# A change to a kernel

A Trainium2 kernel in raw Bass. Each change is traced through the code before it is run; then its result is given, and at the end why.

## The inputs

From the reference program:

~~~python
D_MODEL = 1024
BATCH = 1
SEQ = 512
DEPTH = 1
DEC_BATCH = 8
DEC_SEQ = 4
PAST_LEN = 512
PAGE_SIZE = 128
HEAD_DIM = 64
ATTN_PATTERNS = ((128, 1), (512, 4), (2048, 16))
N_ATTN_GROUPS = len(ATTN_PATTERNS)
HEADS_PER_GROUP = 4
N_HEADS = N_ATTN_GROUPS * HEADS_PER_GROUP
ATTN_WIDTH = N_HEADS * HEAD_DIM
ATTN_MIX_WIDTH = HEADS_PER_GROUP * HEAD_DIM
ROT_DIM = HEAD_DIM // 4
ROPE_THETA = 500000.0
CONV_CH = D_MODEL // 2
CONV_WIDTH = 31
N_BRANCHES = 2
IN_WIDTH = 3 * ATTN_WIDTH + 2 * CONV_CH + N_BRANCHES * D_MODEL
N_EXPERT_GROUPS = 4
EXPERTS_PER_GROUP = 8
N_EXPERTS = N_EXPERT_GROUPS * EXPERTS_PER_GROUP
TOP_K = 2
D_EXPERT = D_MODEL // 2
MOE_BLOCK = 128
DN_ALPHA = (2 * DEPTH) ** 0.25
DN_BETA = (8 * DEPTH) ** -0.25
LN_EPS = 1e-5
SCALE = HEAD_DIM ** -0.5
NEG_INF = -1e30
kernel_name = "dilated_conv_hier_moe_decoder_step"
~~~

The reference program's inputs, by name, type and shape:

~~~text
x_prompt: float32 [1, 512, 1024]
x_sample: float32 [8, 4, 1024]
cache_kv_w128: float32 [1, 8, 128, 2, 4, 64]
cache_kv_w512: float32 [1, 8, 512, 2, 4, 64]
cache_kv_w2048: float32 [1, 8, 512, 2, 4, 64]
state_conv: float32 [1, 8, 30, 512]
w_in: float32 [1, 1024, 5376]
b_in: float32 [1, 5376]
w_dw: float32 [1, 31, 512]
b_dw: float32 [1, 512]
conv_ln_g: float32 [1, 512]
conv_ln_b: float32 [1, 512]
w_conv_out: float32 [1, 512, 1024]
b_conv_out: float32 [1, 1024]
w_attn_out: float32 [1, 256, 1024]
w_o: float32 [1, 1024, 1024]
ln1_g: float32 [1, 1024]
ln1_b: float32 [1, 1024]
w_router_group: float32 [1, 1024, 4]
b_router_group: float32 [1, 4]
w_router_expert: float32 [1, 1024, 32]
b_router_expert: float32 [1, 32]
w_expert_gate: float32 [1, 32, 1024, 512]
w_expert_up: float32 [1, 32, 1024, 512]
w_expert_down: float32 [1, 32, 512, 1024]
ln2_g: float32 [1, 1024]
ln2_b: float32 [1, 1024]
~~~

## The kernel

This version passes the check below. Parts that the changes do not touch are left out, as marked.

~~~python
from contextlib import ExitStack
import numpy as np
import concourse.bass as bass
from concourse import mybir
from concourse.alu_op_type import AluOpType as ALU
F32 = mybir.dt.float32
F32R = mybir.dt.float32r
BF16 = mybir.dt.bfloat16
I32 = mybir.dt.int32
ACT = mybir.ActivationFunctionType
AX_X = mybir.AxisListType.X
P = 128
D = 1024
KD = D // P
SEQ, NB, NT = 512, 8, 4
NS = NB * NT
N = SEQ + NS
HALF = N // 2
# ... lines 19 to 25 left out
HEADS, HD = 4, 64
WIN = (128, 512, 2048)
PAST = 512
ALPHA = 2 ** 0.25
EPS = 1e-5
SCALE = HD ** -0.5
NEG = -1e30
NGRP, NPER = 4, 8
NE = NGRP * NPER
FE = 512
KF = FE // P
BLK = 96
OVER = (2 * N) // BLK
NBLK = NE + OVER
LEVELS = (N - 1) // BLK
SLOTS = 2
CHUNK = 2048
OOB = 1 << 20
TILES = [(t * P, min(P, N - t * P)) for t in range((N + P - 1) // P)]
NTT = len(TILES)
SKEYS = 3 * P + 3 * NS
PKEYS = SEQ + 2 * P
def constants():
    half = HD // 8
# ... lines 50 to 62 left out
    before = np.triu(np.ones((P, P), np.float32), 1)
# ... lines 64 to 78 left out
    token = np.zeros((P, 2, NTT), np.float32)
# ... lines 80 to 89 left out
def build(nc, a, o):
# ... lines 91 to 102 left out
    with ExitStack() as ctx:
        def sb(name, cols, dt=F32, parts=P):
# ... lines 105 to 107 left out
        with nc.sbuf_tensor("region_a", [P, 12288], F32) as ea, nc.sbuf_tensor("region_b", [P, 12288], F32) as eb, nc.sbuf_tensor("z_conv_gates", [P, (MT - V0 - 6) * N], F32) as z2, \
# ... lines 109 to 118 left out
        gidx, rowgate_t = sb("token_rows", NBLK, I32), sb("row_gates", NBLK)
# ... lines 120 to 122 left out
        ps = ctx.enter_context(nc.psum_tensor("ps", [P, 8, 512], F32))
        eye, rot, before = ci[:, 0:P], ci[:, P:2 * P], ci[:, 2 * P:3 * P]
        iota_r = ci[:, 3 * P:3 * P + BLK]
        iota_b = ci[:, 3 * P + BLK:3 * P + BLK + NBLK]
        iota_e = ci[:, 3 * P + BLK + NBLK:3 * P + BLK + NBLK + NE]
        token = ci[:, 3 * P + BLK + NBLK + NE:].rearrange("p (k t) -> p k t", k=2)
# ... lines 129 to 144 left out
        wo = eb[:, 0:KD * D].rearrange("p (k n) -> p k n", k=KD)
# ... lines 146 to 148 left out
        wo_hi = ea_split[:, 0:KD * D].rearrange("p (k n) -> p k n", k=KD)
        wo_lo = eb_split[:, 0:KD * D].rearrange("p (k n) -> p k n", k=KD)
# ... lines 151 to 155 left out
        wco = xt_t[:, 0:CT * D].rearrange("p (k n) -> p k n", k=CT)
# ... lines 157 to 168 left out
        onesb = sb("ones_count", P, BF16)[:, :]
        beforeb = sb("before_count", P, BF16)[:, :]
# ... lines 171 to 179 left out
        wrv = sc[:, 2 * D:2 * D + KD * 36].rearrange("p (k n) -> p k n", k=KD)
        br = sb("b_router", 36)[:, :]
        hrow = z2[:, 0:2048].rearrange("p (s d) -> p s d", s=2)
        xrow = vt_t[:, 0:2 * D].rearrange("p (s d) -> p s d", s=2)
        g1row, b1row = sc[:, 0:D], sc[:, D:2 * D]
        hcol = xt_t[:, 3 * D:4 * D].rearrange("p (k n) -> p k n", k=KD)
        def ln_cols(first, width=1):
            return [small[:, 18 * q + first:18 * q + first + width] for q in range(2)]
        stats, mv, var_e, sd, rs, nmr = ln_cols(0, 12), ln_cols(12, 2), ln_cols(14), ln_cols(15), ln_cols(16), ln_cols(17)
        logits = sb("logits", NTT * 36)
        lg = logits[:, :].rearrange("p (t c) -> p t c", c=36)
        gates = sb("gate_weights", NTT * 2)
        gw = gates[:, :].rearrange("p (k t) -> p k t", k=2)
        mb = sb("choices", NTT * NE, BF16)[:, :].rearrange("p (t e) -> p t e", e=NE)
        at_col = [0]
        def route(*dims):
            n, c = int(np.prod(dims)), at_col[0]
            at_col[0] += n
            names = "abc"[:len(dims)]
            v = vt_t[:, c:c + n]
# ... lines 200 to 215 stand in the diff
            keep_col[0] += n
            names = "abc"[:len(dims)]
            v = wa_t[:, c:c + n]
            return v if len(dims) == 1 else v.rearrange(f"p ({' '.join(names)}) -> p {' '.join(names)}",
                                                        **{names[i]: dims[i] for i in range(1, len(dims))})
        oh, prod, ohg = keep(2, NTT, NE), keep(2, NTT, NE), keep(2, NTT, NE)
        rk, ok, qk, pen = (keep(2, NTT) for _ in range(4))
        cnt, nov, ovst, ovend, ovf = keep(NE), keep(NE), keep(NE), keep(2, NE), keep(OVER + 1)
        ov_le, ohb = keep(OVER, NE), keep(NK, 2, OVER)
        tab_ov = keep(2, OVER)
        ohr_ov = at_t[:, 0:NK * BLK].rearrange("p (i r) -> p i r", r=BLK)
# ... lines 227 to 231 left out
        xg = [xt_t[0:BLK, s * D:(s + 1) * D] for s in range(SLOTS)]
        yo = [vt_t[0:BLK, s * D:(s + 1) * D] for s in range(SLOTS)]
        ecols = [[sc_split[:, s * 1536 + h * 768:s * 1536 + (h + 1) * 768].rearrange("p (k c) -> p k c", k=KD) for h in range(2)]
                 for s in range(SLOTS)]
        act_g, hid = xt_t[0:BLK, 2 * D:2 * D + FE], xt_t[0:BLK, 2 * D + FE:3 * D]
        hcols = [xt_split[:, 3 * D + h * 384:3 * D + (h + 1) * 384].rearrange("p (k c) -> p k c", k=KF) for h in range(2)]
# ... lines 238 to 256 left out
        dve_chain, pool_steps, sp_steps = sem("dve_chain"), sem("pool_steps"), sem("sp_steps")
# ... lines 258 to 276 left out
        xrow_loaded = [sem(f"xrow_loaded{s}") for s in range(2)]
        rows1_loaded, wr_loaded = sem("rows1_loaded"), sem("wr_loaded")
        y_ps, y_used, hvar, hsd, hdone = (
            sem(x) for x in ("y_ps", "y_used", "hvar", "hsd", "hdone"))
        h_stored = [sem(f"h_stored{s}") for s in range(2)]
        ht_ps, ht_sb, lg_ps, lg_sb = sem("ht_ps"), sem("ht_sb"), sem("lg_ps"), sem("lg_sb")
        rmax, rexp, mset, cnt_ps, sel_set, idx_ps, idx_set = (
            sem(x) for x in ("rmax", "rexp", "mset", "cnt_ps", "sel_set", "idx_ps", "idx_set"))
# ... lines 285 to 321 left out
        def _(sp_e):
            def store_rows():
# ... lines 324 to 333 left out
                for g, dst in enumerate((kv0s, kv1s, kv2s)):
                    w = dst.shape[2]
                    for t in range(NT):
                        sp_e.dma_start(dst[0, :, w - NT + t].rearrange("b two h e -> b (two h e)"),
                                       skv[t:NS:NT, g].rearrange("p two c -> p (two c)")).then_inc(stored, 16)
            def load_x(h):
                half = slice(4 * h * N, 4 * (h + 1) * N)
                sp_e.dma_start(xt_t[:, half], a["x_columns"][:, half]).then_inc(x_loaded[h], 16)
            def load_pair(j, pair):
                sp_e.dma_start(wring[:, j % 2].rearrange("p k n -> p (k n)"), w_pairs[pair]).then_inc(win_loaded[j % 2], 16)
            def copy_batch(b):
                for g, dst in enumerate((kv0s, kv1s, kv2s)):
                    w = caches[g].shape[1]
                    keep = dst.shape[2] - NT
                    src = caches[g][bass.ds(b, 1), w - keep:w].rearrange("o s two h e -> (o s two h e)").rearrange("(c f) -> c f", c=32)
                    sp_e.dma_start(dst[0, bass.ds(b, 1), 0:keep].rearrange("o s two h e -> (o s two h e)").rearrange("(c f) -> c f", c=32), src).then_inc(copied, 16)
# ... lines 350 to 385 left out
            load_gu(0, "u", GU_PLACE["u"][0])
            for t in range(NTT):
                c0, n = TILES[t]
                if t == 0:
                    sp_e.dma_start(g1row, a["ln1_g"][0].partition_broadcast(P)).then_inc(rows1_loaded, 16)
                    sp_e.dma_start(b1row, a["ln1_b"][0].partition_broadcast(P)).then_inc(rows1_loaded, 16)
                    sp_e.dma_start(wrv[:, :, 0:4], a["w_router_group"][0].rearrange("(k p) n -> p k n", p=P)).then_inc(wr_loaded, 16)
                    sp_e.dma_start(wrv[:, :, 4:36], a["w_router_expert"][0].rearrange("(k p) n -> p k n", p=P)).then_inc(wr_loaded, 16)
                if t >= 2:
# ... lines 395 to 401 stand in the diff
            load_down(1, DN_PLACE[1])
            sp_e.wait_ge(g_ps, 1)
            load_gu(2, "g", GU_PLACE["g"][0])
            sp_e.wait_ge(u_ps2, 1)
            load_gu(2, "u", GU_PLACE["u"][0])
            def turn(e, odd):
                sp_e.wait_ge(g_ps, e - 1)
                load_gu(e, "g", GU_PLACE["g"][odd])
                sp_e.wait_ge(dn_ps, e - 2)
# ... lines 411 to 422 left out
            sp_e.wait_ge(idx_set, 1)
# ... lines 424 to 426 left out
            with sp_e.If(count > 0):
                with sp_e.Fori(0, count) as i:
                    e = sp_e.value_load(over_i[0:1, bass.ds(i, 1)], min_val=0, max_val=NE - 1)
                    for n, src in enumerate((wg_d, wu_d)):
# ... lines 431 to 436 left out
            for t, (c0, n) in enumerate(TILES):
                sp_e.dma_start(fh[t][0:n], y_dram[c0:c0 + n]).then_inc(fin_loaded[t], 16)
            for t, (c0, n) in enumerate(TILES):
# ... lines 440 to 444 left out
        def _(pe):
            def project(n, s, c, whole=True):
                pe.wait_ge(tile_free, n + 1)
                for half in range(2):
                    cols = slice(half * HALF, (half + 1) * HALF)
                    out, tile = ps[:, 2 * c + half, 0:HALF], slice(c * P, (c + 1) * P)
                    for k in range(KD):
                        if whole:
                            last = pe.matmul(out, wring[:, s, k, tile], xt[:, k, cols], start=k == 0, stop=k == KD - 1)
                            continue
                        pe.matmul(out, w_hi[:, s, k, tile], x_hi[:, k, cols], start=k == 0, stop=False)
                        pe.matmul(out, w_hi[:, s, k, tile], x_lo[:, k, cols], start=False, stop=False)
                        last = pe.matmul(out, w_lo[:, s, k, tile], x_hi[:, k, cols], start=False, stop=k == KD - 1)
# ... lines 458 to 476 left out
            def gate_quarter(q):
                u = q // 2
                t, half, j = u // 2, u % 2, 13 + u // 4
# ... lines 480 to 529 left out
            def cached_keys(i):
# ... lines 531 to 535 left out
                for tile in range(6):
                    g = (0, 1, 1, 1, 1, 2)[tile]
                    q = qbd[:, 2 * g + hp, b * NT:(b + 1) * NT, :].rearrange("p t j -> p (t j)")
                    c0 = g * P + hp * 64 + b * 8
                    if g == 1:
                        t = tile - 1
                        q, c0, w = q[:, 2 * t:2 * t + 2], c0 + 2 * t, 2
# ... lines 543 to 659 left out
            pe.wait_ge(wco_loaded, 16)
            pe.wait_ge(wa_loaded, 16)
            for m in range(KD):
                s = 4 * (m % 2)
                if m >= 2:
                    pe.wait_ge(br_used, m - 1)
                for half in range(2):
                    cols = slice(half * HALF, (half + 1) * HALF)
                    for k in range(CT):
                        pe.matmul(ps[:, s + half, 0:HALF], wco[:, k, m * P:(m + 1) * P], acc[:, k, cols], start=k == 0, stop=k == CT - 1)
# ... lines 670 to 694 stand in the diff
                        pe.matmul(out, ga_hi[:, k, c0:c0 + n], wo_lo[:, k, cols], start=False, stop=False)
                        last = pe.matmul(out, ga_lo[:, k, c0:c0 + n], wo_hi[:, k, cols], start=False, stop=k == KD - 1)
                return last
            pe.wait_ge(br_used, KD - 1)
            for k in range(KD - 2):
                if k % 2 == 0:
                    pe.wait_ge(w_split, SPLIT + k // 2 + 1)
                pe.wait_ge(x_split, 2 + k + 1)
                for t in range(2):
                    rows_out(t, [k])
            pe.wait_ge(w_split, SPLIT + 4)
# ... lines 706 to 736 stand in the diff
            last.then_inc(idx_ps, 1)
            def turn_rows(src):
                for k in range(KD):
                    last = pe.transpose(ps[:, k // 4, (k % 4) * P:(k % 4) * P + BLK], src[:, k:D:KD], eye[0:BLK, 0:BLK])
                return last
            def columns(e, s, rounds):
                pe.wait_ge(gathered[s], 16 * rounds)
                turn_rows(xg[s]).then_inc(xgt_ps, 1)
            def rows_of(e, s, w, bank, done, between):
# ... lines 746 to 756 left out
                last.then_inc(done, 1)
# ... lines 758 to 762 left out
            def down(e, s, place, high, between):
# ... lines 764 to 768 left out
                for c in range(2):
# ... lines 770 to 772 left out
                    for k in range(2 * c, 2 * c + 2):
                        for half in range(2):
                            out, cols = ps[0:BLK, 6 + half, :], slice(half * 512, (half + 1) * 512)
                            pe.matmul(out, hh[:, k, :], hi[:, k, cols], start=k == 0, stop=False)
                            pe.matmul(out, hh[:, k, :], lo[:, k, cols], start=False, stop=False)
                            last = pe.matmul(out, hl[:, k, :], hi[:, k, cols], start=False, stop=k == KF - 1)
# ... lines 779 to 787 left out
            pe.wait_ge(idx_set, 1)
# ... lines 789 to 804 left out
            last.then_inc(idx_ps, 1)
# ... lines 806 to 826 left out
        def _(ac):
            ac.dma_start(colb[:, :], a["columns"]).then_inc(columns_loaded, 16)
            ac.sem_inc(tile_free, 2)
            for h in range(2):
                ac.wait_ge(x_loaded[h], 16)
                ac.copy(x_hi[:, 4 * h:4 * h + 4, :], xt[:, 4 * h:4 * h + 4, :]).then_inc(x_high, 1)
# ... lines 833 to 836 left out
            ac.dma_start(br[:, 0:4], a["b_router_group"][0].partition_broadcast(P)).then_inc(br_loaded, 16)
            ac.dma_start(br[:, 4:36], a["b_router_expert"][0].partition_broadcast(P)).then_inc(br_loaded, 16)
# ... lines 839 to 843 left out
            def high(s, c, first_use):
# ... lines 845 to 847 left out
                ac.copy(w_hi[:, s, :, tile], wring[:, s, :, tile]).then_inc(w_high, 1)
# ... lines 849 to 864 left out
            def gate_unit(u):
                t, half = divmod(u, 2)
# ... lines 867 to 869 left out
            def conv_rows(_):
                ac.wait_ge(u_ps, 1)
                ac.copy(urow_p[0:PAD, :], ps[0:PAD, 6, :])
                ac.copy(urow_s[0:NS, :], ps[0:NS, 7, :]).then_inc(u_sb, 1)
            def key_rows(m):
# ... lines 875 to 877 left out
                g, c0 = m // 2, (m % 2) * 2
                if m < 2:
                    ac.copy(krow[0:32, m % 2], ps[0:32, 6 + m % 2, :].rearrange("p (r c) -> p r c", r=4)).then_inc(k_sb, 1)
                    dst = kv0p[0, 0].rearrange("(p r) two h e -> p r two (h e)", r=4)[:, :, 0, c0 * HD:c0 * HD + P]
                    src = krow[0:32, m % 2]
                else:
                    ac.copy(krow[:, m % 2], ps[:, 6 + m % 2, :].rearrange("p (r c) -> p r c", r=4)).then_inc(k_sb, 1)
# ... lines 885 to 904 left out
            def conv_silu(_):
# ... lines 906 to 908 left out
            def attend(i):
# ... lines 910 to 913 left out
                if 1 <= i <= 16:
# ... lines 915 to 918 left out
                    ac.copy(prt[:, j % 2, 3:6, :], ps[:, 5, 0:3 * P].rearrange("p (m k) -> p m k", m=3)).then_inc(pt_act, 1)
# ... lines 920 to 932 left out
            for j in range(4):
                ac.copy(wo_hi[:, 2 * j:2 * j + 2, :], wo[:, 2 * j:2 * j + 2, :]).then_inc(w_high, 1)
            for m in range(KD):
                ac.wait_ge(merged, m + 1)
                ac.copy(ga_hi[:, m, :], ga[:, m, :]).then_inc(x_high, 1)
            def columns_out(t):
                c1, n1 = TILES[t]
                ac.wait_ge(ht_ps, t + 1)
                if t >= 1:
                    ac.wait_ge(lg_ps, t)
                ac.copy(hcol[:, :, 0:n1], ps[:, 4:6, :].rearrange("p b (k c) -> p (b k) c", k=4)[:, :, 0:n1]).then_inc(ht_sb, 1)
            def root(t):
                n = TILES[t][1]
                ac.wait_ge(hvar, t + 1)
                ac.activation(sd[t % 2][0:n], var_e[t % 2][0:n], ACT.Sqrt).then_inc(hsd, 1)
            root(0)
            root(1)
            columns_out(0)
            columns_out(1)
            for t in range(2, NTT):
                root(t)
                columns_out(t)
            def split_high(w, e, c, place, rounds, done):
                if c == 0:
                    ac.wait_ge(raw_loaded[place], 16 * rounds)
                    if done is not None:
# ... lines 959 to 965 stand in the diff
                for c in range(2):
                    split_high(w, 0, c, GU_PLACE[w][0], 1, None)
            ac.wait_ge(rmax, 1)
# ... lines 969 to 978 stand in the diff
            def hidden_high(e, place=hcols):
                ac.wait_ge(hid_ps_set, e + 1)
                ac.copy(place[0], hid_ps).then_inc(ht_high, 1)
            def rows_back(e, s, rounds):
                ac.wait_ge(dn_ps, e + 1)
                if rounds is not None:
                    ac.wait_ge(scattered[s], 16 * rounds)
                col = slice(e, e + 1) if isinstance(e, int) else bass.ds(e, 1)
                ac.activation(yo[s].rearrange("p (h n) -> p h n", h=2), ps[0:BLK, 6:8, :], ACT.Identity, scale=rowgate[:, col]).then_inc(yo_sb, 1)
# ... lines 988 to 1023 left out
            for c in range(2):
                if c == 0:
                    ac.wait_ge(raw_loaded[DN_PLACE[1]], 16 * (NE // 2))
                part = slice(c * CHUNK, (c + 1) * CHUNK)
                ac.copy(high_part["g"][:, part], raw[DN_PLACE[1]][:, part]).then_inc(high_set["d"], 1)
# ... lines 1029 to 1031 left out
            ac.wait_ge(idx_set, 1)
# ... lines 1033 to 1042 left out
            for t, (c0, n) in enumerate(TILES):
                ac.wait_ge(hvar, NTT + t + 1)
                ac.activation(sd[t % 2][0:n], var_e[t % 2][0:n], ACT.Sqrt).then_inc(hsd, 1)
        @block.vector
        def _(ve):
            chain = [0]
            def link(ins):
                chain[0] += 1
                ins.then_inc(dve_chain, 1)
                ve.wait_ge(dve_chain, chain[0])
            for h in range(2):
                ve.wait_ge(x_high, h + 1)
                ve.tensor_tensor(x_lo[:, 4 * h:4 * h + 4, :], xt[:, 4 * h:4 * h + 4, :], x_hi[:, 4 * h:4 * h + 4, :].bitcast(F32),
                                 ALU.subtract).then_inc(x_split, 1)
# ... lines 1057 to 1077 left out
            for c, dst, win in conv_parts():
                ve.tensor_scalar(dst, win(0), wdw_c[:, c:c + 1], bdw_c[:, c:c + 1], ALU.mult, ALU.add).then_inc(conv_step, 1)
            with ve.Fori(1, TAPS) as k:
                for j, (c, dst, win) in enumerate(conv_parts()):
                    ve.wait_ge(conv_step, 8 * k + j - 7)
                    ve.scalar_tensor_tensor(dst, win(k), wdw_c[:, bass.ds(k * CT + c, 1)], dst, ALU.mult, ALU.add).then_inc(conv_step, 1)
# ... lines 1084 to 1086 left out
            def rotate(m):
# ... lines 1088 to 1090 left out
                ve.tensor_tensor(v2(rtmp[:, m % 2, :]), ps[:, 2 + 2 * (m % 2):4 + 2 * (m % 2), 0:HALF], v2(sin), ALU.mult).then_inc(rot_used, 1)
                link(ve.tensor_tensor(zqkv[:, m, :], zqkv[:, m, :], cos, ALU.mult))
                ve.wait_ge(rot_used, m + 1)
                ve.tensor_tensor(zqkv[:, m, :], zqkv[:, m, :], rtmp[:, m % 2, :], ALU.add).then_inc(rotated, 1)
# ... lines 1095 to 1107 left out
            def sample_turn(_):
# ... lines 1109 to 1111 left out
                ve.tensor_scalar(nmx_s, nmx_s, -SCALE, None, ALU.mult).then_inc(smax, 1)
                ve.wait_ge(sprob, 1)
                link(ve.reciprocal(rinv_s, l_s))
                ve.tensor_scalar(sp, sp, rinv_s, None, ALU.mult).then_inc(spn, 1)
# ... lines 1116 to 1127 left out
            def conv_mean(_):
# ... lines 1129 to 1131 left out
                for half, q0, q1 in ((0, 0, HALF // 4), (1, HALF // 4, P)):
                    n = 4 * (q1 - q0)
                    for c in range(CT):
                        ve.tensor_tensor(by_time[:, c, q0:q1, :], acc[:, c, 4 * q0:4 * q1].rearrange("p (q r) -> p q r", r=4),
                                         ps[:, 2 + half, 0:n].rearrange("p (q r) -> p q r", r=4), ALU.subtract).then_inc(cen_sb, 1)
                ve.tensor_tensor(cen[:, :, SEQ:N], acc[:, :, SEQ:N], ps[:, 3, HALF - NS:HALF].unsqueeze(1).broadcast_to([P, CT, NS]),
                                 ALU.subtract).then_inc(cen_sb, 1)
            def conv_var(_):
                ve.wait_ge(var_ps, 1)
                ve.tensor_scalar(rstd_c, rstd_c, EPS, None, ALU.add).then_inc(veps, 1)
            def conv_root(_):
# ... lines 1143 to 1145 left out
                ve.tensor_tensor(cen.rearrange("p c (h n) -> p c h n", h=2), cen.rearrange("p c (h n) -> p c h n", h=2),
                                 rstd_c.unsqueeze(1).broadcast_to([P, CT, 2, HALF]), ALU.mult).then_inc(cnorm, 1)
            def mask_max(i):
# ... lines 1149 to 1156 left out
                link(ve.tensor_tensor_reduce(prob[:, s, 0:SEQ], sv[:, 0:SEQ], pmask[:, r * SEQ:(r + 1) * SEQ], 1.0, -3e38,
                                             ALU.add, ALU.max, pmx[:, 0:1]))
                link(ve.tensor_tensor_reduce(prob[:, s, SEQ:PKEYS], sv[:, SEQ:PKEYS], pmask[:, 4 * SEQ:4 * SEQ + 2 * P], 1.0, pmx[:, 0:1],
                                             ALU.add, ALU.max, pmx[:, 1:2]))
                ve.tensor_scalar(nmx_p[:, i:i + 1], pmx[:, 1:2], -SCALE, None, ALU.mult).then_inc(pmax, 1)
            def normalise(i):
                ve.wait_ge(pexp, i + 1)
                link(ve.reciprocal(rinv[:, i % 4:i % 4 + 1], l_p[:, i:i + 1]))
                ve.tensor_scalar(prob[:, i % 2, :], prob[:, i % 2, :], rinv[:, i % 4:i % 4 + 1], None, ALU.mult).then_inc(pnorm, 1)
            def columns(q):
                ve.wait_ge(pv_ps, 4 * q + 4)
                for hh in range(2):
                    rows = slice(64 * hh, 64 * hh + 64)
# ... lines 1170 to 1187 left out
            for kind, i, _ in steps:
# ... lines 1189 to 1191 left out
            def merged_low(m):
                ve.wait_ge(x_high, 2 + m + 1)
                ve.tensor_tensor(ga_lo[:, m, :], ga[:, m, :], ga_hi[:, m, :].bitcast(F32), ALU.subtract).then_inc(x_split, 1)
            for m in range(KD):
# ... lines 1196 to 1198 left out
                ve.scalar_tensor_tensor(v2(gc[:, m, :]), ps[:, s:s + 2, 0:HALF], bco_c[:, m:m + 1], v2(gc[:, m, :]), ALU.add, ALU.mult)
                ve.tensor_tensor(v2(ga[:, m, :]), ps[:, s + 2:s + 4, 0:HALF], v2(ga[:, m, :]), ALU.mult).then_inc(br_used, 1)
                if m >= 3 and m < 7:
                    j = m - 3
                    ve.wait_ge(w_high, SPLIT + j + 1)
                    two = slice(2 * j, 2 * j + 2)
                    ve.tensor_tensor(wo_lo[:, two, :], wo[:, two, :], wo_hi[:, two, :].bitcast(F32), ALU.subtract).then_inc(w_split, 1)
                if m >= 2:
                    merged_low(m - 2)
            merged_low(KD - 2)
            merged_low(KD - 1)
            def statistics(rows, s, n, done, eps):
                for half in range(2):
                    st = ve.bn_stats(stats[s][0:n, 6 * half:6 * half + 6], rows[:, half * 512:(half + 1) * 512])
# ... lines 1213 to 1300 stand in the diff
                link(ve.tensor_copy(ovend[:, 0, :], nov))
            def over_sums():
                cur = 0
                for sh in (1, 2, 4, 8, 16):
                    ve.tensor_copy(ovend[:, 1 - cur, 0:sh], ovend[:, cur, 0:sh])
                    link(ve.tensor_tensor(ovend[:, 1 - cur, sh:NE], ovend[:, cur, sh:NE], ovend[:, cur, 0:NE - sh], ALU.add))
                    cur = 1 - cur
                link(ve.tensor_tensor(ovst, ovend[:, 1, :], nov, ALU.subtract))
            oe = ovend[:, 1, :]
            def over_levels():
                link(ve.tensor_scalar(qk, rk, float(BLK), None, ALU.is_ge))
                for j in range(2, LEVELS + 1):
                    link(ve.scalar_tensor_tensor(qk, rk, float(j * BLK), qk, ALU.is_ge, ALU.add))
                link(ve.tensor_scalar(pen, qk, 0.5, -1e6, ALU.is_lt, ALU.mult))
                link(ve.scalar_tensor_tensor(rk, qk, -float(BLK), rk, ALU.mult, ALU.add))
                link(ve.tensor_tensor(rk, rk, pen, ALU.add))
            def over_blocks():
                link(ve.tensor_tensor(prod, oh, ovst.unsqueeze(1).unsqueeze(1).broadcast_to([P, 2, NTT, NE]), ALU.mult))
                link(ve.tensor_reduce(ok, prod, AX_X, ALU.add))
                link(ve.scalar_tensor_tensor(ok, qk, float(NE - 1), ok, ALU.add, ALU.add))
            okf, rkf = (x.rearrange("p k t -> p (k t)") for x in (ok, rk))
            B3 = [P, NK, OVER]
            def over_rows(k):
                ve.tensor_tensor(ohr_ov[:, k * NTT:(k + 1) * NTT, :], iota_r.unsqueeze(1).broadcast_to(R5),
                                 rk[:, k, :].unsqueeze(2).to_broadcast(R5), ALU.is_equal)
            def over_places():
                link(ve.tensor_tensor(ohb[:, :, 0, :], iota_b[:, NE:NBLK].unsqueeze(1).broadcast_to(B3),
                                      okf.unsqueeze(2).to_broadcast(B3), ALU.is_equal))
                link(ve.tensor_tensor(ohb[:, :, 1, :], ohb[:, :, 0, :], gw.rearrange("p k t -> p (k t)").unsqueeze(2).to_broadcast(B3), ALU.mult))
                for k in range(2):
                    rows = slice(k * NTT, (k + 1) * NTT)
                    link(ve.tensor_tensor(ohb[:, rows, 0, :], ohb[:, rows, 0, :], token[:, 0, :].unsqueeze(2).to_broadcast([P, NTT, OVER]), ALU.mult))
            def over_experts():
                link(ve.tensor_tensor(ov_le, oe.unsqueeze(1).broadcast_to([P, OVER, NE]),
                                      iota_b[:, 0:OVER].unsqueeze(2).to_broadcast([P, OVER, NE]), ALU.is_le))
                link(ve.tensor_reduce(ovf[:, 0:OVER], ov_le, AX_X, ALU.add))
                link(ve.tensor_scalar(ovf[:, 0:OVER], ovf[:, 0:OVER], float(NE - 1), None, ALU.min))
                link(ve.tensor_copy(ovf[:, OVER:OVER + 1], oe[:, NE - 1:NE]))
                ve.tensor_copy(over_i[:, :], ovf).then_inc(over_set, 1)
            def over_listed():
                ve.wait_ge(idx_ps, 3)
                number, spare = tab_ov[0:BLK, 0, :], tab_ov[0:BLK, 1, :]
                link(ve.tensor_copy(number, ps[0:BLK, 5, 0:OVER]))
                ve.tensor_scalar(rowgate[:, NE:NBLK], ps[0:BLK, 5, OVER:2 * OVER], 1.0 / ALPHA, None, ALU.mult)
                link(rows_listed(number, spare, gidx[0:BLK, NE:NBLK]))
                ve.nop().then_inc(over_set, 1)
            def split_low(w, e, c, place, high=None):
                ve.wait_ge(high_set[w], 2 * e + c + 1)
                part = slice(c * CHUNK, (c + 1) * CHUNK)
                ve.tensor_tensor(low_part[place][:, part], raw[place][:, part], high_part[high or w][:, part].bitcast(F32),
                                 ALU.subtract).then_inc(low_set[w], 1)
            def columns_low(e, s):
                ve.wait_ge(xgt_high, e + 1)
                ve.tensor_tensor(ecols[s][1], rows_ps, ecols[s][0].bitcast(F32), ALU.subtract).then_inc(xgt_sb, 1)
            def hidden_low(e, place=hcols):
                ve.wait_ge(ht_high, e + 1)
                ve.tensor_tensor(place[1], hid_ps, place[0].bitcast(F32), ALU.subtract).then_inc(ht_low, 1)
            def multiply(e):
                ve.wait_ge(u_ps2, e + 1)
                ve.wait_ge(gact_sb, e + 1)
                ve.tensor_tensor(hid, ps[0:BLK, 3, :], act_g, ALU.mult).then_inc(hact_sb, 1)
# ... lines 1362 to 1378 left out
            ve.wait_ge(idx_ps, 2)
# ... lines 1380 to 1411 left out
            with ve.If(count > 0):
                with ve.Fori(0, count) as i:
                    ve.wait_ge(xgt_ps, i + NE + 1)
                    ve.tensor_copy(xgt, rows_ps).then_inc(xgt_sb, 1)
                    for f in range(KF):
                        ve.wait_ge(gact_sb, KF * i + NE + f + 1)
                        ve.tensor_tensor(hact[:, f, :], ps[:, 4, 0:BLK], gact[:, f, :], ALU.mult).then_inc(hact_sb, 1)
            ve.wait_ge(rows2_loaded, 32)
            for t, (c0, n) in enumerate(TILES):
                s, hs = t % 2, fh[t][0:n]
# ... lines 1422 to 1426 left out
                ve.scalar_tensor_tensor(hs, hs, rs[s][0:n], b2row[0:n], ALU.mult, ALU.add).then_inc(fdone, 1)
        @block.gpsimd
        def _(po):
# ... lines 1430 to 1435 left out
            po.tensor_copy(beforeb[:, :], before).then_inc(pads_set, 1)
            def low(n, s, c):
# ... lines 1438 to 1440 left out
                po.tensor_tensor(w_lo[:, s, :, tile], wring[:, s, :, tile], w_hi[:, s, :, tile].bitcast(F32), ALU.subtract).then_inc(w_split, 1)
# ... lines 1442 to 1462 left out
            for m in range(KD):
                po.wait_ge(br_used, m + 1)
                po.tensor_tensor(ga[:, m, :], ga[:, m, :], gc[:, m, :], ALU.add).then_inc(merged, 1)
            po.memset(xt_t[:, 0:SLOTS * D], 0.0).then_inc(xg_zero, 1)
            for t, (c0, n) in enumerate(TILES):
                po.wait_ge(hdone, t + 1)
                for rows in (h_dram, y_dram):
                    po.dma_start(rows[c0:c0 + n], hrow[0:n, t % 2, :]).then_inc(h_stored[t % 2], 16)
            po.wait_ge(idx_set, 1)
            po.wait_ge(h_stored[0], 96)
            po.wait_ge(h_stored[1], 64)
            def gather(s, col, done, copied_sem, value):
# ... lines 1475 to 1477 left out
                else:
                    po.tensor_copy(index, gidx[0:BLK, col]).then_inc(copied_sem, 1)
                    po.wait_ge(copied_sem, value)
                po.sem_inc(pool_steps, 1)
                po.indirect_dma_start(out=xg[s], out_offset=None, in_=h_dram,
                                      in_offset=bass.IndirectOffsetOnAxis(ap=index, axis=0),
                                      bounds_check=N - 1, oob_is_err=False).then_inc(done, 16)
            def scatter(s, col, done, copied_sem, value):
# ... lines 1486 to 1488 left out
                else:
                    po.tensor_copy(index, gidx[0:BLK, col]).then_inc(copied_sem, 1)
                    po.wait_ge(copied_sem, value)
                po.sem_inc(pool_steps, 1)
                po.indirect_dma_start(out=y_dram, out_offset=bass.IndirectOffsetOnAxis(ap=index, axis=0),
                                      in_=yo[s], in_offset=None, bounds_check=N - 1, oob_is_err=False, compute_op=ALU.add).then_inc(done, 16)
# ... lines 1495 to 1549 left out
def laid_out(inputs):
# ... lines 1551 to 1555 left out
    tiles = []
    for two in range(2):
# ... lines 1558 to 1564 left out
    tiles = np.concatenate(tiles)
# ... lines 1566 to 1582 left out
~~~

## The check

Each version is built for the chip and then run in the instruction-level simulator with its race detector on. The run must end, and the outputs must be finite and agree with the reference within bounds. A version can fail by a data race, a semaphore race, a deadlock, NaN or inf, wrong values, a read of memory that it has not written, or a refusal by the build. The simulator fills memory that was never written with NaN and refuses most reads of bytes that still belong to an earlier tile. The race detector takes semaphore waits and drains, with what follows from them, as order. Queue order serves between TensorE's matmuls and transposes, except in the row-tile case below; on another engine it does not order a compute instruction's write after an earlier compute instruction's read, whatever the distance. It also counts as data races, when nothing orders them, two engines on one PSUM bank and 32-partition quadrant, reads included; two matmuls from different row tiles of one tiling mode into one bank and quadrant; and two Pool instructions in which different Q7 cores both read or both write the same 16 partitions, the cores being counted from each operand's start partition. A wait on an engine's compute instruction covers its earlier compute instructions. Most reads of SBUF or PSUM bytes last written under another tensor's name are refused, padding included.

## Change 1, to the kernel above

~~~diff
--- before.py
+++ after.py
@@ -200,16 +200,16 @@
             return v if len(dims) == 1 else v.rearrange(f"p ({' '.join(names)}) -> p {' '.join(names)}",
                                                         **{names[i]: dims[i] for i in range(1, len(dims))})
         NK = 2 * NTT
-        ohr, ohr_f = route(NK * BLK // 2).bitcast(BF16).rearrange("p (i r) -> p i r", r=BLK), route(NK, BLK)
-        oht = route(NK * NE).bitcast(BF16).rearrange("p (i two e) -> p i two e", two=2, e=NE)
+        ohr_f, ohn = route(NK, BLK), route(2, NTT, NE)
         route(2048 - at_col[0])
-        emf, rt32, io32 = route(NTT * NE), route(NTT, NE), route(NTT, NE)
+        emf, rt32, io32 = route(NTT * NE), route(NTT, NE), route(NE)
         em = emf.rearrange("p (t e) -> p t e", e=NE)
         em4 = emf.rearrange("p (t g e) -> p t g e", g=NGRP, e=NPER)
-        rt_a4, rt_b4, rt_c4, rt_g3, io4 = (route(NTT, NGRP) for _ in range(5))
+        rt_b4, rt_c4, rt_g3 = (route(NTT, NGRP) for _ in range(3))
+        io4 = route(NGRP)
         v12, e12 = route(2, NTT), route(2, NTT)
         m1, i1, rt_d = route(NTT), route(NTT), route(NTT)
-        tabf = route(2, NE)
+        spare_row = route(NE)
         keep_col = [0]
         def keep(*dims):
             n, c = int(np.prod(dims)), keep_col[0]
@@ -395,7 +395,7 @@
                     sp_e.wait_ge(y_used, t - 1)
                 src = x_p[:, t, :] if t < 4 else x_s
                 sp_e.dma_start(xrow[0:n, t % 2, :], src).then_inc(xrow_loaded[t % 2], 16)
-            sp_e.wait_ge(y_ps, NTT)
+            sp_e.wait_ge(y_ps, NTT + 1)
             load_gu(1, "g", GU_PLACE["g"][1])
             load_down(0, DN_PLACE[0])
             load_gu(1, "u", GU_PLACE["u"][1])
@@ -670,25 +670,38 @@
                     for k in range(2):
                         last = pe.matmul(ps[:, s + 2 + half, 0:HALF], wa[:, k, m * P:(m + 1) * P], at[:, k, cols], start=k == 0, stop=k == 1)
                 last.then_inc(br_ps, 1)
-            def router(t):
+            def turn_tile(t):
                 c0, n = TILES[t]
-                if t == 0:
-                    pe.wait_ge(wr_loaded, 32)
                 pe.wait_ge(hdone, t + 1)
                 if t >= 1:
                     pe.wait_ge(ht_sb, t)
                 for k in range(KD):
                     last = pe.transpose(ps[:, 4 + k // 4, (k % 4) * P:(k % 4) * P + n], hrow[0:n, t % 2, k * P:(k + 1) * P], eye[0:n, 0:n])
                 last.then_inc(ht_ps, 1)
+            def logit_tile(t):
+                n = TILES[t][1]
+                if t == 0:
+                    pe.wait_ge(wr_loaded, 32)
                 pe.wait_ge(ht_sb, t + 1)
                 if t >= 2:
                     pe.wait_ge(lg_sb, t - 1)
                 for k in range(KD):
                     last = pe.matmul(ps[0:n, 6 + t % 2, 0:36], hcol[:, k, 0:n], wrv[:, k, :], start=k == 0, stop=k == KD - 1)
                 last.then_inc(lg_ps, 1)
-            def rows_out(t, ks):
+            def counts(t):
+                n = TILES[t][1]
+                for u in range(t):
+                    pe.matmul(ps[:, 3, t * NE:(t + 1) * NE], onesb, mb[:, u, :], start=u == 0, stop=False)
+                return pe.matmul(ps[:, 3, t * NE:(t + 1) * NE], beforeb[0:n, :], mb[0:n, t, :], start=t == 0, stop=True)
+            def listed(t):
+                n = TILES[t][1]
+                for k in range(2):
+                    last = pe.matmul(ps[0:BLK, 2, 0:NE], ohr_f[0:n, k * NTT + t, :], ohn[0:n, k, t, :],
+                                     start=t == 0 and k == 0, stop=t == NTT - 1 and k == 1)
+                return last
+            def rows_out(t, ks, halves=(0, 1)):
                 c0, n = TILES[t]
-                for half in range(2):
+                for half in halves:
                     out, cols = ps[0:n, 2 * (t % 2) + half, :], slice(half * 512, (half + 1) * 512)
                     for k in ks:
                         pe.matmul(out, ga_hi[:, k, c0:c0 + n], wo_hi[:, k, cols], start=k == 0, stop=False)
@@ -706,31 +719,43 @@
             pe.wait_ge(x_split, 2 + KD)
             for t in range(2):
                 rows_out(t, range(KD - 2, KD)).then_inc(y_ps, 1)
-            for t in range(2, NTT):
-                pe.wait_ge(y_used, t - 1)
-                rows_out(t, range(KD)).then_inc(y_ps, 1)
-                if t == 2:
-                    router(0)
-                router(t - 1)
-            router(NTT - 1)
-            pe.wait_ge(mset, 1)
+            pe.wait_ge(y_used, 1)
+            rows_out(2, range(KD), [0])
+            turn_tile(0)
+            rows_out(2, range(KD), [1]).then_inc(y_ps, 1)
+            logit_tile(0)
+            turn_tile(1)
+            pe.wait_ge(y_used, 2)
+            rows_out(3, range(KD), [0])
+            logit_tile(1)
+            turn_tile(2)
+            rows_out(3, range(KD), [1]).then_inc(y_ps, 1)
+            logit_tile(2)
+            pe.wait_ge(y_used, 3)
+            rows_out(4, range(KD), [0]).then_inc(y_ps, 1)
+            turn_tile(3)
+            rows_out(4, range(4), [1])
+            logit_tile(3)
+            rows_out(4, range(4, KD), [1]).then_inc(y_ps, 1)
+            pe.wait_ge(y_used, 4)
+            pe.wait_ge(mset, NTT - 1)
+            for t in range(NTT - 1):
+                last = counts(t)
+            last.then_inc(cnt_ps, 1)
+            turn_tile(4)
+            logit_tile(4)
+            pe.wait_ge(sel_set, 1)
+            for t in range(NTT - 1):
+                listed(t)
+            pe.wait_ge(mset, NTT)
+            counts(4).then_inc(cnt_ps, 1)
             for t, (c0, n) in enumerate(TILES):
-                for u in range(t):
-                    pe.matmul(ps[:, 0, t * NE:(t + 1) * NE], onesb, mb[:, u, :], start=u == 0, stop=False)
-                last = pe.matmul(ps[:, 0, t * NE:(t + 1) * NE], beforeb[0:n, :], mb[0:n, t, :], start=t == 0, stop=True)
+                last = pe.matmul(ps[:, 3, NTT * NE:(NTT + 1) * NE], onesb[0:n, :], mb[0:n, t, :], start=t == 0, stop=t == NTT - 1)
             last.then_inc(cnt_ps, 1)
-            for t, (c0, n) in enumerate(TILES):
-                last = pe.matmul(ps[:, 1, 0:NE], onesb[0:n, :], mb[0:n, t, :], start=t == 0, stop=t == NTT - 1)
-            last.then_inc(cnt_ps, 1)
-            for i in range(NK):
-                if i % NTT == 0:
-                    pe.wait_ge(sel_set, i // NTT + 1)
-                n = TILES[i % NTT][1]
-                last = pe.matmul(ps[0:BLK, 2, 0:2 * NE], ohr[0:n, i, :], oht[0:n, i, :, :].rearrange("p two e -> p (two e)"),
-                                 start=i == 0, stop=i == NK - 1)
-            last.then_inc(idx_ps, 1)
+            pe.wait_ge(sel_set, 2)
+            listed(4).then_inc(idx_ps, 1)
             pe.wait_ge(sel_set, 3)
-            pe.wait_ge(rexp, 4)
+            pe.wait_ge(rexp, 3)
             for i in range(NK):
                 n = TILES[i % NTT][1]
                 last = pe.matmul(ps[0:BLK, 3, 0:NE], ohr_f[0:n, i, :], ohg[0:n, i // NTT, i % NTT, :], start=i == 0, stop=i == NK - 1)
@@ -959,7 +984,7 @@
                         ac.wait_ge(done, e)
                 part = slice(c * CHUNK, (c + 1) * CHUNK)
                 ac.copy(high_part[w][:, part], raw[place][:, part]).then_inc(high_set[w], 1)
-            ac.wait_ge(y_ps, NTT)
+            ac.wait_ge(y_ps, NTT + 1)
             for s in range(2):
                 ac.wait_ge(krow_stored[s], 16 * 3)
             for w in "gu":
@@ -969,10 +994,8 @@
             ac.activation(rt_g3, rt_g3, ACT.Exp).then_inc(rexp, 1)
             ac.wait_ge(rmax, 2)
             ac.activation(rt_d, rt_d, ACT.Exp).then_inc(rexp, 1)
-            ac.wait_ge(cnt_ps, 2)
-            ac.copy(cnt, ps[:, 1, 0:NE]).then_inc(rexp, 1)
-            ac.wait_ge(sel_set, 2)
-            ac.copy(ohr_f, ohr).then_inc(rexp, 1)
+            ac.wait_ge(cnt_ps, 3)
+            ac.copy(cnt, ps[:, 3, NTT * NE:(NTT + 1) * NE]).then_inc(rexp, 1)
             def columns_high(e, s):
                 ac.wait_ge(xgt_ps, e + 1)
                 ac.copy(ecols[s][0], rows_ps).then_inc(xgt_high, 1)
@@ -1213,88 +1236,105 @@
                 link(st)
                 link(ve.bn_aggr(mv[s][0:n], stats[s][0:n, :]))
                 ve.tensor_scalar(var_e[s][0:n], mv[s][0:n, 1:2], eps, None, ALU.add).then_inc(done, 1)
-            S4, S32 = [P, NTT, NGRP], [P, NTT, NE]
             ve.wait_ge(ci_loaded, 16)
-            ve.tensor_scalar(io4, iota_e[:, 0:4].unsqueeze(1).broadcast_to(S4), -64.0, None, ALU.add)
-            link(ve.tensor_scalar(io32, iota_e.unsqueeze(1).broadcast_to(S32), -64.0, None, ALU.add))
+            ve.tensor_scalar(io4, iota_e[:, 0:4], -64.0, None, ALU.add)
+            link(ve.tensor_scalar(io32, iota_e, -64.0, None, ALU.add))
             ve.wait_ge(rows1_loaded, 32)
             ve.wait_ge(br_loaded, 32)
-            def logits_out(t):
-                n = TILES[t][1]
-                ve.wait_ge(lg_ps, t + 1)
-                ve.tensor_tensor(lg[0:n, t, :], ps[0:n, 6 + t % 2, 0:36], br[0:n], ALU.add).then_inc(lg_sb, 1)
-            for t, (c0, n) in enumerate(TILES):
+            L4, L32 = lg[:, :, 0:4], lg[:, :, 4:36]
+            def bc(x, shape):
+                return x.to_broadcast(shape)
+            def norm_tile(t):
+                c0, n = TILES[t]
                 s = t % 2
-                ve.wait_ge(y_ps, t + 1)
-                ve.wait_ge(xrow_loaded[s], 16 * (t // 2 + 1))
-                if t >= 2:
-                    ve.wait_ge(h_stored[s], 32 * (t // 2))
-                    ve.wait_ge(ht_ps, t - 1)
                 hs = hrow[0:n, s, :]
-                ve.scalar_tensor_tensor(hs.rearrange("p (h n) -> p h n", h=2), xrow[0:n, s, :].rearrange("p (h n) -> p h n", h=2), ALPHA,
-                                        ps[0:n, 2 * s:2 * s + 2, :], ALU.mult, ALU.add).then_inc(y_used, 1)
-                ve.wait_ge(y_used, t + 1)
-                statistics(hrow[0:n, s, :], s, n, hvar, EPS)
+                parts = 2 if t == NTT - 1 else 1
+                width = D // parts
+                for part in range(parts):
+                    ve.wait_ge(y_ps, t + part + 1)
+                    if part == 0:
+                        ve.wait_ge(xrow_loaded[s], 16 * (t // 2 + 1))
+                        if t >= 2:
+                            ve.wait_ge(h_stored[s], 32 * (t // 2))
+                            ve.wait_ge(ht_ps, t - 1)
+                    cols, banks = slice(part * width, (part + 1) * width), slice(2 * s + part, 2 * s + part + 2 // parts)
+                    ve.scalar_tensor_tensor(hs[:, cols].rearrange("p (h n) -> p h n", n=512), xrow[0:n, s, cols].rearrange("p (h n) -> p h n", n=512),
+                                            ALPHA, ps[0:n, banks, :], ALU.mult, ALU.add).then_inc(y_used, 1)
+                    ve.wait_ge(y_used, t + part + 1)
+                    for half in range(part * 2 // parts, (part + 1) * 2 // parts):
+                        st = ve.bn_stats(stats[s][0:n, 6 * half:6 * half + 6], hs[:, half * 512:(half + 1) * 512])
+                    if part == 0 and parts == 2:
+                        link(st)
+                        route_tile(NTT - 2)
+                link(st)
+                link(ve.bn_aggr(mv[s][0:n], stats[s][0:n, :]))
+                ve.tensor_scalar(var_e[s][0:n], mv[s][0:n, 1:2], EPS, None, ALU.add).then_inc(hvar, 1)
                 link(ve.scalar_tensor_tensor(hs, hs, mv[s][0:n, 0:1], g1row[0:n], ALU.subtract, ALU.mult))
                 ve.wait_ge(hsd, t + 1)
                 link(ve.reciprocal(rs[s][0:n], sd[s][0:n]))
                 ve.scalar_tensor_tensor(hs, hs, rs[s][0:n], b1row[0:n], ALU.mult, ALU.add).then_inc(hdone, 1)
-                if t >= 2:
-                    logits_out(t - 2)
-            logits_out(NTT - 2)
-            logits_out(NTT - 1)
-            ve.wait_ge(lg_sb, NTT)
-            def bc(x, shape):
-                return x.to_broadcast(shape)
-            L4, L32 = lg[:, :, 0:4], lg[:, :, 4:36]
-            link(ve.tensor_reduce(m1, L4, AX_X, ALU.max))
-            link(ve.tensor_tensor(rt_a4, L4, bc(m1.unsqueeze(2), S4), ALU.is_equal))
-            link(ve.tensor_tensor(rt_c4, io4, rt_a4, ALU.mult))
-            link(ve.tensor_reduce(i1, rt_c4, AX_X, ALU.min))
-            link(ve.tensor_tensor(rt_a4, io4, bc(i1.unsqueeze(2), S4), ALU.is_equal))
-            link(ve.tensor_scalar(rt_b4, rt_a4, -1.0, 1e30, ALU.add, ALU.mult))
-            link(ve.tensor_tensor(em4, L32.rearrange("p t (g e) -> p t g e", g=NGRP),
-                                  bc(rt_b4.unsqueeze(3), [P, NTT, NGRP, NPER]), ALU.add))
-            for k in range(2):
-                link(ve.tensor_reduce(v12[:, k, :], em, AX_X, ALU.max))
-                link(ve.tensor_tensor(rt32, em, bc(v12[:, k, :].unsqueeze(2), S32), ALU.is_equal))
-                link(ve.tensor_tensor(rt32, rt32, io32, ALU.mult))
-                link(ve.tensor_reduce(e12[:, k, :], rt32, AX_X, ALU.min))
-                link(ve.tensor_tensor(oh[:, k], io32, bc(e12[:, k, :].unsqueeze(2), S32), ALU.is_equal))
-                if k == 0:
-                    link(ve.scalar_tensor_tensor(em, oh[:, 0], -3e38, em, ALU.mult, ALU.add))
-            ve.tensor_tensor(mb, oh[:, 0], oh[:, 1], ALU.add).then_inc(mset, 1)
-            ve.tensor_tensor(rt_g3, L4, bc(m1.unsqueeze(2), S4), ALU.subtract).then_inc(rmax, 1)
-            ve.tensor_tensor(rt_d, v12[:, 1, :], v12[:, 0, :], ALU.subtract).then_inc(rmax, 1)
-            ohi = oh.rearrange("p k t e -> p (k t) e")
-            ve.tensor_scalar(oht[:, :, 0, :], ohi, token[:, 0, 0:1], None, ALU.mult)
-            for k in range(2):
-                link(ve.tensor_tensor(oht[:, k * NTT:(k + 1) * NTT, 1, :], oh[:, k], bc(token[:, 1, :].unsqueeze(2), S32), ALU.mult))
-            ve.wait_ge(cnt_ps, 1)
-            link(ve.tensor_tensor(prod, oh, ps[:, 0, 0:NTT * NE].rearrange("p (t e) -> p t e", e=NE).unsqueeze(1)
-                                  .broadcast_to([P, 2, NTT, NE]), ALU.mult))
-            link(ve.tensor_reduce(rk, prod, AX_X, ALU.add))
-            R5 = [P, NTT, BLK]
-            for k in range(2):
-                ve.tensor_tensor(ohr[:, k * NTT:(k + 1) * NTT, :], iota_r.unsqueeze(1).broadcast_to(R5),
-                                 rk[:, k, :].unsqueeze(2).to_broadcast(R5), ALU.is_equal).then_inc(sel_set, 1)
-            ve.wait_ge(rexp, 1)
-            link(ve.tensor_reduce(i1, rt_g3, AX_X, ALU.add))
-            ve.wait_ge(rexp, 2)
-            link(ve.scalar_tensor_tensor(m1, rt_d, 1.0, i1, ALU.add, ALU.mult))
-            link(ve.reciprocal(gw[:, 0, :], m1))
-            ve.tensor_tensor(gw[:, 1, :], gw[:, 0, :], rt_d, ALU.mult)
+            def route_tile(t):
+                n = TILES[t][1]
+                ve.wait_ge(lg_ps, t + 1)
+                ve.tensor_tensor(lg[0:n, t, :], ps[0:n, 6 + t % 2, 0:36], br[0:n], ALU.add).then_inc(lg_sb, 1)
+                ve.wait_ge(lg_sb, t + 1)
+                one = slice(t, t + 1)
+                link(ve.tensor_reduce(m1[:, one], L4[:, t, :], AX_X, ALU.max))
+                link(ve.scalar_tensor_tensor(rt_c4[:, t, :], L4[:, t, :], m1[:, one], io4, ALU.is_equal, ALU.mult))
+                link(ve.tensor_reduce(i1[:, one], rt_c4[:, t, :], AX_X, ALU.min))
+                link(ve.tensor_scalar(rt_b4[:, t, :], io4, i1[:, one], -1e30, ALU.not_equal, ALU.mult))
+                link(ve.tensor_tensor(em4[:, t], L32[:, t, :].rearrange("p (g e) -> p g e", g=NGRP),
+                                      bc(rt_b4[:, t, :].unsqueeze(2), [P, NGRP, NPER]), ALU.add))
+                for k in range(2):
+                    v, e = v12[:, k, one], e12[:, k, one]
+                    link(ve.tensor_reduce(v, em[:, t, :], AX_X, ALU.max))
+                    link(ve.scalar_tensor_tensor(rt32[:, t, :], em[:, t, :], v, io32, ALU.is_equal, ALU.mult))
+                    link(ve.tensor_reduce(e, rt32[:, t, :], AX_X, ALU.min))
+                    if k == 0:
+                        link(ve.tensor_scalar(oh[:, 0, t, :], io32, e, None, ALU.is_equal))
+                        link(ve.scalar_tensor_tensor(em[:, t, :], oh[:, 0, t, :], -3e38, em[:, t, :], ALU.mult, ALU.add))
+                ve.scalar_tensor_tensor(mb[:, t, :], io32, e12[:, 1, one], oh[:, 0, t, :], ALU.is_equal, ALU.add).then_inc(mset, 1)
+                link(ve.tensor_scalar(oh[:, 1, t, :], io32, e12[:, 1, one], None, ALU.is_equal))
+            def rank_tiles(a, b, done):
+                tiles, n = slice(a, b), b - a
+                link(ve.tensor_tensor(ohn[:, :, tiles, :], oh[:, :, tiles, :],
+                                      token[:, 0, tiles].unsqueeze(1).unsqueeze(3).broadcast_to([P, 2, n, NE]), ALU.mult))
+                ve.wait_ge(cnt_ps, done)
+                link(ve.tensor_tensor(prod[:, :, tiles, :], oh[:, :, tiles, :], ps[:, 3, a * NE:b * NE].rearrange("p (t e) -> p t e", e=NE)
+                                      .unsqueeze(1).broadcast_to([P, 2, n, NE]), ALU.mult))
+                link(ve.tensor_reduce(rk[:, :, tiles], prod[:, :, tiles, :], AX_X, ALU.add))
+                for k in range(2):
+                    last = ve.tensor_tensor(ohr_f[:, k * NTT + a:k * NTT + b, :], iota_r.unsqueeze(1).broadcast_to([P, n, BLK]),
+                                            bc(rk[:, k, tiles].unsqueeze(2), [P, n, BLK]), ALU.is_equal)
+                last.then_inc(sel_set, 1)
             def rows_listed(number, spare, dst):
                 link(ve.tensor_scalar(spare, number, 0.5, float(OOB), ALU.is_lt, ALU.mult))
                 return ve.scalar_tensor_tensor(dst, number, -1.0, spare, ALU.add, ALU.add)
+            norm_tile(0)
+            norm_tile(1)
+            norm_tile(2)
+            route_tile(0)
+            route_tile(1)
+            norm_tile(3)
+            route_tile(2)
+            norm_tile(4)
+            rank_tiles(0, NTT - 1, 1)
+            route_tile(4)
+            rank_tiles(NTT - 1, NTT, 2)
             ve.wait_ge(idx_ps, 1)
-            tv, te = tabf[0:BLK, 0, :], tabf[0:BLK, 1, :]
-            link(ve.tensor_copy(te, ps[0:BLK, 2, NE:2 * NE]))
-            link(ve.scalar_tensor_tensor(tv, te, float(P), ps[0:BLK, 2, 0:NE], ALU.mult, ALU.add))
-            rows_listed(tv, te, gidx[0:BLK, 0:NE]).then_inc(idx_set, 1)
+            rows_listed(ps[0:BLK, 2, 0:NE], spare_row[0:BLK], gidx[0:BLK, 0:NE]).then_inc(idx_set, 1)
+            S4, R5 = [P, NTT, NGRP], [P, NTT, BLK]
+            ve.tensor_tensor(rt_g3, L4, bc(m1.unsqueeze(2), S4), ALU.subtract).then_inc(rmax, 1)
+            ve.tensor_tensor(rt_d, v12[:, 1, :], v12[:, 0, :], ALU.subtract).then_inc(rmax, 1)
+            ve.wait_ge(rexp, 1)
+            link(ve.tensor_reduce(m1, rt_g3, AX_X, ALU.add))
+            ve.wait_ge(rexp, 2)
+            link(ve.scalar_tensor_tensor(m1, rt_d, 1.0, m1, ALU.add, ALU.mult))
+            link(ve.reciprocal(gw[:, 0, :], m1))
+            link(ve.tensor_tensor(gw[:, 1, :], gw[:, 0, :], rt_d, ALU.mult))
             ve.tensor_tensor(ohg, oh, gw.unsqueeze(3).to_broadcast([P, 2, NTT, NE]), ALU.mult).then_inc(sel_set, 1)
             def over_counts():
-                ve.wait_ge(rexp, 4)
+                ve.wait_ge(rexp, 3)
                 link(ve.tensor_scalar(nov, cnt, float(BLK), None, ALU.is_gt))
                 for j in range(2, LEVELS + 1):
                     link(ve.scalar_tensor_tensor(nov, cnt, float(j * BLK), nov, ALU.is_gt, ALU.add))
~~~

### Trace

1. Hunks in order.
- Buffers: `ohr`, `oht`, `rt_a4` and `tabf` go. `ohr_f` (960 columns), `ohn` (320) and `spare_row` remain or arrive. `io32` and `io4` shrink to one row.
- SP: the wait on `y_ps` becomes `NTT + 1`.
- PE: `router` is split into `turn_tile` and `logit_tile`. `counts` goes to bank 3 columns `t*32`, `listed` to bank 2, and `rows_out` takes `halves`. The per-expert total goes to bank 3 columns 160:192. `cnt_ps` gets three increments.
- ACT: `y_ps` becomes `NTT + 1`. `cnt` is read from bank 3 after `cnt_ps` 3, and the `ohr_f` copy goes, so `rexp` ends at 3.
- DVE: `norm_tile`, `route_tile` and `rank_tiles` replace the batch code. Tile 4 is normed in two parts.

2. Constants: N = 544, so there are five tiles, the last with n = 32. NTT = 5, NE = 32, NK = 10, BLK = 96. Increments of `y_ps`: tiles 0 and 1 give 2, tile 2 gives 3, tile 3 gives 4, and tile 4 gives 5 (half 0) and 6 (half 1). That is NTT + 1 = 6, which matches the SP and ACT waits.

3. Does the interleaving deadlock at the start? PE passes `y_used` 1 and reaches `turn_tile(0)`, which needs `hdone` 1. DVE `norm_tile(0)` needs `y_ps` 1 and `hsd` 1, and ACT `root(0)` needs `hvar` 1. PE then gives `y_ps` 3 and runs `logit_tile(0)`, which needs `ht_sb` 1. ACT `columns_out(0)` follows `root(1)`, needing `hvar` 2, and from PE `norm_tile(1)` needs only `y_ps` 2. No cycle here.

4. Middle trips. `turn_tile(2)` needs `hdone` 3. `norm_tile(2)` needs `y_ps` 3 (given), `ht_ps` 1 and `hsd` 3; `root(2)` comes after `columns_out(1)`, which needs `ht_ps` 2 and `lg_ps` 1, both given. `logit_tile(2)` needs `lg_sb` 1 from `route_tile(0)`, which stands after `norm_tile(2)` and waits on `lg_ps` 1. `turn_tile(3)` needs `hdone` 4; before it DVE does `route_tile(1)` (`lg_ps` 2) and `norm_tile(3)` (`y_ps` 4, `ht_ps` 2), while `root(3)` follows `columns_out(2)` (`ht_ps` 3, `lg_ps` 2). All are met earlier.

5. Last trips. `logit_tile(3)` needs `ht_sb` 4 and `lg_sb` 2. DVE part 0 of tile 4 needs `y_ps` 5, then `route_tile(3)` needs `lg_ps` 4, after which `mset` is 4. PE waits `mset` 4, runs four counts and gives `cnt_ps` 1. `turn_tile(4)` needs `hdone` 5, whose part 1 needs `y_ps` 6, already given. `rank_tiles(0, 4, 1)` gives `sel_set` 1; `route_tile(4)` needs `lg_ps` 5, and PE issued `logit_tile(4)` before its wait on `sel_set`. The queue drains.

6. Are banks 0 to 3 free when they are rewritten? `rows_out(2)` uses banks 0 and 1 after `y_used` 1; `rows_out(3)` uses 2 and 3 after `y_used` 2; `rows_out(4)` uses 0 and 1 after `y_used` 3. Counts enter bank 3 after `pe.wait_ge(y_used, 4)`, which is tile 3's read. DVE reads tile 4 as bank 0 (`slice(0, 1)`), then bank 1 (`slice(1, 2)`). While it reads bank 0, PE may write bank 1, a different bank. Those are closed.

7. Accumulation flags. `rows_out(4, range(4), [1])` starts bank 1 at k = 0. `logit_tile(3)` then writes bank 7, so the bits of bank 1 survive for k = 4 to 7. In bank 3 each count group finishes before the next one starts; by the Trainium skill's PSUM page, `first_mm` clears bits over the bank and not data, so finished sums stay. `listed` opens bank 2 at t = 0, k = 0 and only adds until tile 4, and nothing else writes bank 2 between.

8. Reuse in SBUF. `ohr_f` and `ohn` lie at `vt_t` columns 0:1280, on `xrow`. Their first writes are in `rank_tiles`, after `norm_tile(4)` has read `xrow` and linked. Work buffers of `route_tile` start at column 2048, past `xrow`. `oh` in `wa_t` follows the branch matmuls, since DVE waited on `y_ps`. The zeroing of unused `logits` rows for tile 4 is not printed; the removed batch code read the same rows.

9. Values. `ohn` multiplies by `token[:, 0, tiles]`, dropping `te * P`. The contents of `token` are left out, but `over_places` already uses `token[:, 0, :]` as the whole number fed to `rows_listed`. `rows_listed` has one PSUM input, with `spare` in SBUF, so VectorE's limit of one PSUM tensor input holds.

10. The first read of bank 3 by DVE: `rank_tiles(0, 4, 1)` reads `ps[:, 3, 0:128]` after `cnt_ps` 1. Can PE write bank 3 meanwhile? Its next writes there are `counts(4)`, behind `pe.wait_ge(sel_set, 1)`. `sel_set` rises after the linked `prod` multiply. In between PE touches only banks 4 to 7, and bank 2 after `sel_set`. Ordered.

11. The second read of bank 3: `rank_tiles(4, 5, 2)` waits `ve.wait_ge(cnt_ps, 2)` and reads `ps[:, 3, 128:160]`. What gives the 2? `counts(4).then_inc(cnt_ps, 1)`. The next PE instructions, with no wait between, are five matmuls `ps[:, 3, NTT * NE:(NTT + 1) * NE]`, columns 160:192 of the same bank on all 128 partitions. PE next waits on `sel_set` 2 only after them. So once `cnt_ps` is 2, DVE's multiply and the totals' matmuls are both free to run.

12. Could another wait order them? DVE takes no wait on `cnt_ps` 3, and PE takes none on the multiply. The columns are disjoint, but the conflict is per bank and quadrant: the PSUM page of the Trainium skill says a TensorE write beside a VectorE read in one bank × quadrant collides even at disjoint columns. The removed code kept counts in bank 0 and the total in bank 1, which separated them.

13. A second pair in the same place: ACT does `ac.wait_ge(cnt_ps, 3)` and copies `ps[:, 3, 160:192]`. DVE's multiply on bank 3 needs only `cnt_ps` 2, and nothing orders ACT against it. Two readers on one bank and quadrant also count.

14. The remainder. The later gate matmuls into `ps[0:BLK, 3, 0:NE]` wait `sel_set` 3 and `rexp` 3, so ACT's copy is done. `m1` is rewritten after `rexp` 1, which follows `rmax` 1 and so the read in `rt_g3`. `rexp` totals 3, matching both waits.

15. Weighing: no deadlock or build refusal shows in the printed lines. The unordered pair of step 11 is on the only path and independent of data; that of step 13 adds to it. The forecast is a data race on PSUM bank 3, between the totals' matmuls and the tile 4 rank read.

Verdict before the run: it fails with a data race (chance of passing: 4 in 100).

### Result

The version failed with a data race.

~~~text
PsumBankConflict: PSUM bank conflict (core 0): DVE READ(ps) and the earlier PE WRITE(ps) both use PSUM bank 3, partitions 0-31, and nothing orders them: the earlier instruction is PE instruction #2447 and engine DVE is only synchronized with PE instructions through #2443.
Prior Instruction I-2481 :  PE Matmult out=[dt.float32@ps_set+1696:[[4096, 128], [1, 32]]] in=[dt.bfloat16@choices_set+96:[[160, 128], [1, 32]], dt.bfloat16@ones_count_set:[[128, 128], [1, 128]]] start_tensor_calc=False stop_tensor_calc=False tile_size=(128, 128) tile_position=(0, 0) 
Current Instruction I-4496 : DVE TensorTensor wait:S[cnt_ps]>=2 out=[dt.float32@w_attn_set+448:[[2048, 128], [160, 2], [1, 32]]] in=[dt.float32@w_attn_set+128:[[2048, 128], [160, 2], [1, 32]], dt.float32@ps_set+1664:[[4096, 128], [0, 2], [1, 32]]] op=AluOpType.mult  update:S[dve_chain]++1
~~~

## Trying a fix

Step 11 found this fault: the message's DVE multiply, waiting on `cnt_ps` 2, reads columns 128:160 (`ps_set+1664`) beside the totals' matmul into 160:192 (`ps_set+1696`). A later DVE wait alone would leave step 13's ACT read unordered; giving the totals bank 1 separates both.

~~~diff
--- before.py
+++ after.py
@@ -751,5 +751,5 @@
             counts(4).then_inc(cnt_ps, 1)
             for t, (c0, n) in enumerate(TILES):
-                last = pe.matmul(ps[:, 3, NTT * NE:(NTT + 1) * NE], onesb[0:n, :], mb[0:n, t, :], start=t == 0, stop=t == NTT - 1)
+                last = pe.matmul(ps[:, 1, 0:NE], onesb[0:n, :], mb[0:n, t, :], start=t == 0, stop=t == NTT - 1)
             last.then_inc(cnt_ps, 1)
             pe.wait_ge(sel_set, 2)
@@ -996,5 +996,5 @@
             ac.activation(rt_d, rt_d, ACT.Exp).then_inc(rexp, 1)
             ac.wait_ge(cnt_ps, 3)
-            ac.copy(cnt, ps[:, 3, NTT * NE:(NTT + 1) * NE]).then_inc(rexp, 1)
+            ac.copy(cnt, ps[:, 1, 0:NE]).then_inc(rexp, 1)
             def columns_high(e, s):
                 ac.wait_ge(xgt_ps, e + 1)
~~~

Bank 3 then has only the rank read after `cnt_ps` 2. Bank 1 is free: PE has passed `mset` 5, which follows DVE's read of tile 4's second half. Its next printed writers, `turn_rows`, stand behind PE's wait on `rexp` 3, hence behind ACT's copy. No semaphore count changes. What remains is a second fault hidden by the first, perhaps in left-out lines around the reused buffers; the printed order shows none. Chance of passing: 86 in 100.

The patched version passed the check.

The run confirms that the totals in bank 1 remove the conflict on the only fault reported; the patched version was not run on a chip. The patch cures the fault with no added wait, so the totals' matmuls may still run beside DVE's tile 4 rank read. It gives up only the total's place in bank 3. The two edits belong together, and the printed lines show no further place to mend. The reason given above against a later DVE wait was false: `ACT`'s copy already stands behind `ac.wait_ge(rmax, 2)`, and DVE raises `rmax` only after the linked multiply. A DVE wait on `cnt_ps` 3 in place of 2 would also have ordered the reported pair.

## Why change 1 failed

The rule that decides the case stands in the check and on the PSUM page of the Trainium skill: a conflict is counted per bank and 32-partition quadrant, so disjoint columns do not help. Before the change the counts lay in bank 0 and the total in bank 1.

A chip would be harmed where the two overlap: on trn2 a TensorE write beside a VectorE read in one bank and quadrant raises `PSUM_COLLISION`, and the read can return wrong data. The failing version was not run on a chip.

The trace in hindsight. The forecast before the run was right. Steps 11 and 12 decided it and hold. Step 13 is false, and so is the part of step 15 that counts its pair. ACT's copy of the total waits on more than `cnt_ps` 3: ACT first passes its waits on `rmax` 1 and 2. DVE gives both after `rank_tiles(NTT - 1, NTT, 2)`, whose multiply is linked, so the copy was ordered after the multiply even in the failing version. Steps 8 and 9 rested partly on left-out lines, the unused `logits` rows and the contents of `token`. The pass of the patched version settles both for the check, as it does the absence of deadlock in steps 3 to 5.

To carry over. When a change packs several matmul results into one PSUM bank and 32-partition quadrant, check for each semaphore increment that a reader waits on which PE writes to that place follow before PE's next wait on the reader. Before calling two accesses unordered, follow the waits that stand earlier in each engine's stream as well. Disjoint columns do not separate a reader from them.
